# A change to a kernel

A Trainium2 kernel in raw Bass. Each change is traced through the code before it is run; then its result is given, and at the end why.

## The inputs

From the reference program:

~~~python
D_MODEL = 1024
BATCH = 1
SEQ = 512
DEPTH = 1
GRID_W = 64
CTX_LEN = 256
MIX_WIDTH = D_MODEL
POOL_WIDTH = MIX_WIDTH // 2
N_POOL_GROUPS = 4
POOL_GROUP_DIM = POOL_WIDTH // N_POOL_GROUPS
POOL_WINDOWS = (2, 4, 8, 16)
ATTN_WIDTH = MIX_WIDTH - POOL_WIDTH
N_HEADS = 8
HEAD_DIM = ATTN_WIDTH // N_HEADS
NA_KH = 8
NA_KW = 16
NA_QB = 16
NA_KB = 32
NA_NCB = GRID_W // NA_QB
D_FF = 4 * D_MODEL
N_MOD = 6
EPS = 1e-6
N_MEM = 256
MLA_HEADS = 4
QK_NOPE = 128
QK_ROPE = 64
QK_HEAD = QK_NOPE + QK_ROPE
V_HEAD = 128
Q_LORA = 384
KV_LORA = 256
ROPE_THETA = 10000.0
Q_BLOCK = 128
HG_HEADS = 4
HG_DK = 128
HG_DV = 128
HG_CHUNK = 64
MEM_HEADS = 4
MEM_HEAD_DIM = 128
MLA_WIDTH = MLA_HEADS * V_HEAD
HG_KWIDTH = HG_HEADS * HG_DK
HG_WIDTH = HG_HEADS * HG_DV
MEM_WIDTH = MEM_HEADS * MEM_HEAD_DIM
MIX_WIDTH_2 = MLA_WIDTH + HG_WIDTH + MEM_WIDTH
D_FF_2 = -(-8 * D_MODEL // (3 * 256)) * 256
IN_WIDTH = Q_LORA + KV_LORA + QK_ROPE + 2 * HG_KWIDTH + 2 * HG_WIDTH + MEM_WIDTH
def setup_inputs(seed=0):
    out = dict(first_inputs(seed))
    for name, value in second_inputs(seed + 1).items():
        if name != "x":
            out[name + "_2"] = value
    return out
def setup_inputs(seed=0):
    import zlib
    import numpy as np
    out = dict(_drawn_inputs(seed))
    spreads = {}
    factors = {'rpb': 8.0,
     'q_a_norm_2': 3.98,
     'mla_q_norm_2': 4.108,
     'mla_k_norm_2': 4.073,
     'hg_lb_logits_2': 8.0,
     'hg_out_norm_2': 4.307,
     'mem_q_norm_2': 3.57,
     'mla_out_norm_2': 3.622,
     'mem_out_norm_2': 3.83,
     'norm_ffn_2': 2.766}
    for name, (base, spread) in spreads.items():
        noise = np.random.default_rng([zlib.crc32(name.encode()), seed]).standard_normal(out[name].shape)
        drawn = base * np.exp(spread * noise) if base else spread * noise
        out[name] = __import__('jax').numpy.asarray(drawn.astype(out[name].dtype))
    for name, factor in factors.items():
        out[name] = (out[name] * factor).astype(out[name].dtype)
    return out
~~~

## The kernel

This version passes the check below. Parts that the changes do not touch are left out, as marked.

~~~python
import itertools
from collections import namedtuple
import numpy as np
import concourse.bass as bass
from concourse import mybir
F32 = mybir.dt.float32
F32R = mybir.dt.float32r
U8 = mybir.dt.uint8
I32 = mybir.dt.int32
ALU = mybir.AluOpType
ACT = mybir.ActivationFunctionType
AX = mybir.AxisListType.X
EPS = 1e-6
NEG = -1e30
NRAW = 4
NHL = 3
CB = 8
# ... lines 18 to 20 left out
    at = 0
# ... lines 22 to 30 left out
O_ID, O_PERM, O_NA, O_CAUSAL, O_INVF, NCST = 0, 128, 256, 1024, 1152, 1153
WIDE = {"w_in": (12, 16), "w_mem_kv_2": (4, 8), "w_in_2": (14, 18), "w_ukv_2": (4, 8)}
HALF = {"w_mlp_out": 16, "w_down_2": 11, "w_out_2": 4}
def plan_weights():
    plan = []
    def tile(name, m, ks, raw=False):
        plan.extend((name, k, m, raw) for k in ks)
    def wide(name, m0, ks):
        plan.extend((name, k, m0 + j, False) for k in ks for j in range(4))
    def group(tiles, ks):
        plan.extend((name, k, m, False) for k in ks for name, m in tiles)
    late = iter([(sec, k) for sec in range(2, 6) for k in range(8)])
    def mod_rows():
        sec, k = next(late)
        plan.extend(("w_mod", k, 8 * sec + j, True) for j in range(8))
# ... lines 46 to 61 stand in the diff
        tile("w_out", m, range(8))
    group([("w_mem_kv_2", m) for m in range(4)], range(8))
    wide("w_mem_kv_2", 4, range(8))
    for half in range(2):
        if half == 0:
            group([("w_mlp_in", m) for m in range(4)], range(8))
        for m in range(4 if half == 0 else 0, 16):
            tile("w_mlp_in", 16 * half + m, range(8))
        for m in range(8):
            if half == 0:
                mod_rows()
            tile("w_mlp_out", m, range(16 * half, 16 * half + 16))
    group([("w_in_2", m) for m in (10, 11, 12, 13)], range(8))
# ... lines 75 to 89 left out
    for half in range(2):
# ... lines 91 to 103 left out
def _wide(name, m):
    lo, hi = WIDE.get(name, (0, 0))
# ... lines 106 to 108 left out
    for at, b in enumerate(PLAN):
# ... lines 110 to 115 left out
    for at, b in enumerate(PLAN):
# ... lines 117 to 124 left out
PLACE, SPLIT, COUNT, RAISED, ROWS = _tables()
SPLIT_AT = list(SPLIT)
def done(name, k, m):
    return COUNT[PLACE[name, k, m]]
# ... lines 129 to 132 left out
def reach(name, k, m, chunks=NHL):
    n, c = number(name, k, m), PLACE[name, k, m] // CB
    return sum(SPLIT_AT[i] < c + NRAW for i in range(min(n + chunks, len(SPLIT))))
# ... lines 136 to 138 left out
    def wait_ge(self, sem, value):
        if value > self.met.get(sem.name, 0):
            self.engine.wait_ge(sem, value)
            self.met[sem.name] = value
SIGNALS = (
    "raw0 raw1 raw2 raw3 vec_in xq0_in xq1_in ident_in ctx_in cst_in pool_in xn_in bias0_in bias1_in vo_in mem_in "
# ... lines 145 to 151 stand in the diff
    "scores biased top expd recip scaled turned turned_sb weighed attended "
    "mix y y_sq m_sq k_mem v_mem post xt_sum "
    "mk_sq mk_n relu relu_sq y_half y_full lb_v lb_a "
    "post2 add2_v add2_g f_raw sig gate kk q_raw q_silu qk masks angle trig vt_a vt_v "
    "r0_mm r0_cp r0_px r0_v r0_ex r0_a r0_g r1_mm r1_cp r1_px r1_v r1_ex r1_a r1_g "
    "mq mq_sq mq_n gg om_n gg_silu gg_n "
    "lat qp qp_sq qp_g kg k_sq kg_g rope_mm rope qn qn_sq q_n kn kn_sq k_n col col_sb vl_mm vl_a vl_v "
    "mix2_hi mix2 part x2_s x2 ga silu_g gm gu x_out"
).split()
Signals = namedtuple("Signals", SIGNALS)
def before(**stages):
# ... lines 163 to 170 stand in the diff
REST = before(h1=4, hc=4, hm=4, h2=4)
LO = before(b=32, h3=8, lat=5, ml=4, h4=8, fb=22)
ROOTS = ("x ctx mem mix pre_mlp mk0 mk1 mk2 mk3 post_mlp h3 mq0 mq1 mq2 mq3 hg0 hg1 hg2 hg3 lq lk q0 q1 q2 q3 "
         "k0 k1 k2 k3 om ol ffn").split()
# ... lines 175 to 179 left out
def summed(name):
    return SUMMED.index(name) + 1
# ... lines 182 to 211 left out
    for half in range(2):
# ... lines 213 to 223 left out
    for half in range(2):
# ... lines 225 to 228 left out
BANK = _banks()
def build(nc, xt, xn, ctxt, memt, pos, wall, vec, cst, invc, hmask, rpbw, poolw, out):
    s = Signals(*[nc.alloc_semaphore(f"s_{n}") for n in SIGNALS])
    raw_in = (s.raw0, s.raw1, s.raw2, s.raw3)
    bias_in = (s.bias0_in, s.bias1_in)
    mask_in = (s.mask0_in, s.mask1_in)
    K = 1024
    base = 16512
    def at(name, offset, shape, dt=F32):
        return nc.alloc_sbuf_tensor_at(name, shape, dt, offset=base + offset)
    xT = at("xT", 0, [128, 8, 512])
    hH = at("hH", 16 * K, [128, 8, 512], F32R)
    hL = at("hL", 32 * K, [128, 8, 512], F32R)
    raw = [at("raw", (48 + 4 * i) * K, [128, CB * 128]) for i in range(NRAW)]
    wH = [at("wH", (64 + 4 * i) * K, [128, CB * 128], F32R) for i in range(NHL)]
    wL = [at("wL", (76 + 4 * i) * K, [128, CB * 128], F32R) for i in range(NHL)]
    tm = [at("tmp", (88 + 2 * i) * K, [128, 512]) for i in range(4)]
    rs = [at("rs", (96 + 2 * i) * K, [128, 512]) for i in range(2)]
    acc = [at("acc", (100 + 2 * i) * K, [128, 512]) for i in range(2)]
# ... lines 248 to 250 left out
    ones = at("ones", t0 + 5312, [128, 128])
    mod = at("mod", t0 + 5824, [128, 48, 2])
    coef = at("coef", t0 + 6208, [128, 5, 8])
# ... lines 254 to 256 left out
    R = t0 + 6656
# ... lines 258 to 261 left out
    hcH = at("hcH", R, [128, 8, 256], F32R)
    hcL = at("hcL", R + 8 * K, [128, 8, 256], F32R)
# ... lines 264 to 266 left out
    kT = at("kT", R + 32 * K, [128, 4, 512])
    kcT = at("kcT", R + 40 * K, [128, 4, 256])
    vO = at("vO", R + 44 * K, [128, 3, 512])
    vC = at("vC", R + 50 * K, [128, 2, 512])
# ... lines 271 to 277 stand in the diff
    bra = [at("bra", Q + 2880 * i, [128, 720]) for i in range(2)]
    bms = [at("bms", Q + 5760 + 3 * K * i, [128, 3, 256]) for i in range(2)]
    P1 = [at("P", Q + 11904 + 2 * K * i, [128, 512]) for i in range(3)]
    PT1 = [at("PTs", Q + 18048 + 2 * K * i, [128, 512]) for i in range(2)]
# ... lines 282 to 325 left out
    bank = [nc.alloc_psum_tensor(f"bank{i}", [128, 512], F32)[:, :] for i in range(8)]
    STAT = bank[7]
# ... lines 328 to 335 left out
    ident = cs[:, O_ID:O_ID + 128]
    perm = cs[:, O_PERM:O_PERM + 128]
    cc = vcs("cc")
# ... lines 339 to 353 left out
    def tensor_program():
        pe = Queue(nc.tensor)
        matmul, transpose = nc.tensor.matmul, nc.tensor.transpose
        freed = [None] * 8
        def claim(b):
            if freed[b]:
                pe.wait_ge(*freed[b])
            return bank[b]
        def weights(name, k, m, width=1):
# ... lines 363 to 365 left out
            lo, hi = p % CB * 128, (p % CB + width) * 128
# ... lines 367 to 371 left out
        def tile(name, m, ks, outs, part=None):
            for n, k in enumerate(ks):
                if part is not None and n not in part:
                    continue
                w_h, w_l, raise_ = weights(name, k, m)
                for o, x in outs:
                    x_h, x_l, sem, value = x(k)
                    pe.wait_ge(sem, value)
                    mm = products(o, w_h, w_l, x_h, x_l, n == 0, n == len(ks) - 1)
                if raise_:
                    mm.then_inc(s.product, 1)
        def group(tiles, ks, x, outs, beside=None):
            for n, k in enumerate(ks):
                x_h, x_l, sem, value = x(k)
                pe.wait_ge(sem, value)
                for (name, m), o in zip(tiles, outs):
                    w_h, w_l, raise_ = weights(name, k, m)
                    mm = products(o, w_h, w_l, x_h, x_l, n == 0, n == len(ks) - 1)
                    if raise_:
                        mm.then_inc(s.product, 1)
                if beside is not None:
                    beside(k)
        def rows(name, m0, ks, tokens, outs, beside=None):
            for n, k in enumerate(ks):
                w_h, w_l, raise_ = weights(name, k, m0, 4)
                for x, o in zip(tokens, outs):
# ... lines 398 to 401 left out
                    mm = matmul(o, x_l, w_h, start=False, stop=n == len(ks) - 1)
                if raise_:
                    mm.then_inc(s.product, 1)
                if beside is not None:
                    beside(k)
        def statistic(name, parts, n=512):
            o = claim(7)
            for i, (sq, lo, hi) in enumerate(parts):
                mm = matmul(o[:, 0:n], ones[lo:hi, :], sq, start=i == 0, stop=i == len(parts) - 1)
            mm.then_inc(s.summed, 1)
            freed[7] = s.root, logged(name)
        def scores(a, i, parts):
            o = claim(a.sc(i))
            for lhsT, rhs, c0, c1, first, last in parts:
                mm = matmul(o[:, c0:c1], lhsT, rhs, start=first, stop=last)
            mm.then_inc(s.scores, 1)
            freed[a.sc(i)] = s.expd, a.base + i + 1
        def turn(a, i):
            o = claim(a.pt(i))
            pe.wait_ge(s.scaled, a.base + i + 1)
            for c in range(0, a.w(i), 128):
                mm = transpose(o[:, c:c + 128], a.P[i % 3][:, c:c + 128], ident)
            mm.then_inc(s.turned, 1)
            freed[a.pt(i)] = s.turned_sb, a.base + i + 1
        def weigh(a, i, o, values):
            pe.wait_ge(s.turned_sb, a.base + i + 1)
            for n, v in enumerate(values):
                mm = matmul(o, v, a.PT[i % 2][:, 128 * n:128 * n + 128], start=n == 0, stop=n == len(values) - 1)
# ... lines 430 to 448 stand in the diff
            o = claim(7)
            pe.wait_ge(s.mod_acc, 8 * (sec - 1))
            for j in range(8):
# ... lines 452 to 486 stand in the diff
            freed[b] = s.k, 2 * (m - 8) + 1
            freed[b2] = s.k, 2 * (m - 8) + 2
            g = m - 8
            o = claim(b3)
            pe.wait_ge(s.pooled, POOL_STEPS[g])
            pe.wait_ge(s.pool_in, 32)
# ... lines 493 to 499 stand in the diff
                    for i in range(n)]
        outs = [claim(i) for i in range(6)]
        rows("w_in", 12, range(8), tokens(hH, hL, X1, 4) + tokens(hcH, hcL, XC, 2), outs, first_values)
# ... lines 503 to 526 left out
        for i in range(near.n + 3):
            if i < near.n:
                near_scores(i)
            if 0 <= i - 2 < near.n:
# ... lines 531 to 537 stand in the diff
        group([("w_out", m) for m in range(4)], range(8), MX, [claim(BANK["w_out", m]) for m in range(4)])
        for m in range(4):
            freed[BANK["w_out", m]] = s.y_sq, m + 1
        for m in range(4, 8):
            tile("w_out", m, range(8), [(claim(BANK["w_out", m]), MX)])
            freed[BANK["w_out", m]] = s.y_sq, m + 1
            if m == 5:
                pe.wait_ge(s.add_v, ADD_V.m + 7)
                statistic("mem", [(acc[1][:, 0:256], 0, 128)], 256)
        def XM(k):
            return hmH[:, k, :], hmL[:, k, :], s.rest_g if k % 2 else s.rest_v, REST.hm + k // 2 + 1
        def mixer_statistic(k):
            if k == 1:
                pe.wait_ge(s.add_g, ADD_G.y + 7)
# ... lines 552 to 556 left out
        outs = [claim(BANK["mem_v", i]) for i in range(2)]
        sums = claim(7)
        def residual_sums(k):
            pe.wait_ge(s.sq, SQ.xt + k + 1)
            matmul(sums, ones[:, :], tm[2 + k % 2][:, :], start=k == 0, stop=k == 7).then_inc(s.xt_sum, 1)
        rows("w_mem_kv_2", 4, range(8), tokens(hmH, hmL, XM, 2), outs, residual_sums)
        freed[7] = s.root, logged("pre_mlp")
# ... lines 564 to 567 left out
        for half in range(2):
# ... lines 569 to 593 left out
        group(fs, range(8), X3, [claim(BANK[t]) for t in fs])
# ... lines 595 to 609 left out
        def recurrence(which):
            ee, aa, px = EE[which], AA[which], PX[which]
            for n, h in enumerate((which, which + 2)):
                mm0, cp0, g0, v0, a0 = 11 * n, 8 * n, 10 * n, 5 * n, 3 * n
                def level(j, lhs, rhs):
                    b = next(ring)
                    o = claim(b)
                    for c in range(4):
                        d = slice(128 * c, 128 * c + 128)
                        mm = matmul(o[:, d], lhs[:, d], rhs[:, d], start=True, stop=True)
# ... lines 620 to 637 left out
                for c in range(3):
                    mm = transpose(o[:, 128 * c:128 * c + 128], ek[:, 128 * c:128 * c + 128], ident)
# ... lines 640 to 647 left out
                for c in range(3):
                    d = slice(128 * c, 128 * c + 128)
                    mm = matmul(o[:, d], ek[:, d], vt[:, c, 128 * h:128 * h + 128], start=True, stop=True)
# ... lines 651 to 657 left out
                for c in range(4):
                    d = slice(128 * c, 128 * c + 128)
                    mm = matmul(o[:, d], vt[:, c, 128 * h:128 * h + 128], aa[:, d], start=True, stop=c == 0)
                    if c:
                        mm = matmul(o[:, d], px[:, 0, 128 * (c - 1):128 * c], eq[:, d], start=False, stop=True)
# ... lines 663 to 690 left out
        def value_rows(n):
            outs = [claim(BANK["vl", 2 * n + i]) for i in range(2)]
            for k in range(2):
# ... lines 694 to 696 left out
                for i, o in enumerate(outs):
                    t = slice(256 * n + 128 * i, 256 * n + 128 * i + 128)
                    mm = products(o, x_h[:, t], x_l[:, t], w_h, w_l, k == 0, k == 1)
# ... lines 700 to 710 left out
        def dense(d):
# ... lines 712 to 729 left out
            elif d < 30:
                j = d - 28
                if j == 0:
                    o = claim(7)
                    pe.wait_ge(s.root, rooted("lk"))
                    for i in range(4):
                        mm = matmul(o[:, i:i + 1], rs[0][0:1, 128 * i:128 * i + 128], ones[0:1, 0:1], start=True,
# ... lines 737 to 824 left out
        for half in range(2):
# ... lines 826 to 845 left out
    def scalar_program():
# ... lines 847 to 849 left out
        held = [None] * 4
        def ahead(name, k, m, chunks=NHL):
            nonlocal split_n
            while split_n < reach(name, k, m, chunks):
                i = split_n
                c = SPLIT_AT[i]
                n = sum(b is not None for b in PLAN[c * CB:c * CB + CB]) * 128
                act.wait_ge(raw_in[c % NRAW], 16 * (c // NRAW + 1))
                if i >= NHL:
                    act.wait_ge(s.product, chunk_done(i - NHL))
                activation(wH[i % NHL][:, 0:n], raw[c % NRAW][:, 0:n], ACT.Copy).then_inc(s.w_hi, 1)
                split_n += 1
        def room(t):
            if held[t]:
                act.wait_ge(*held[t])
        def copy(dst, src, sem, scale=None):
            if scale is None:
                activation(dst, src, ACT.Copy).then_inc(sem, 1)
            else:
                activation(dst, src, ACT.Copy, scale=scale).then_inc(sem, 1)
        def root(name, features, dst, n=512, from_=None):
            if from_ is None:
                act.wait_ge(s.summed, summed(name))
            else:
                act.wait_ge(*from_)
            activation(dst[:, 0:n], STAT[:, 0:n], ACT.Ln, bias=eps[:, 0:1], scale=1.0 / features).then_inc(s.root, 1)
            act.wait_ge(s.root, logged(name))
            activation(dst[:, 0:n], dst[:, 0:n], ACT.Exp, scale=-0.5).then_inc(s.root, 1)
        def square(dst, src, sem):
            activation(dst, src, ACT.Square).then_inc(sem, 1)
        def exponent(a, i):
# ... lines 881 to 883 left out
            activation(a.P[i % 3][:, 0:w], bank[a.sc(i)][:, 0:w], ACT.Exp, bias=small[i % 6][:, 0:1], scale=a.scale,
# ... lines 885 to 888 left out
            act.wait_ge(s.weighed, max(a.base, g - 1))
            copy(a.PT[i % 2][:, 0:w], bank[a.pt(i)][:, 0:w], s.turned_sb)
        nc.scalar.dma_start(vecs[:, :], vec).then_inc(s.vec_in, 16)
# ... lines 892 to 947 stand in the diff
                g = m - 8
                act.wait_ge(s.pool_mm, g + 1)
                copy(up[:, g, 0:512], bank[BANK["pool", g]], s.pool_y, vc("pool_scale", g))
        for k in range(8):
            ahead("w_in", k, 12)
        act.wait_ge(s.product, done("w_in", 7, 15))
# ... lines 954 to 956 left out
        def near_out(i):
# ... lines 958 to 962 left out
            activation(tm[0][:, :].rearrange("p (r c) -> p c r", c=64),
                       bank[near.o(i)].rearrange("p (c r) -> p c r", r=8), ACT.Copy).then_inc(s.attended, 1)
            act.wait_ge(s.attended, n + 1)
            copy(hH[:, 4 + n, :], tm[0][:, :], s.hi)
        act.wait_ge(s.rest_g, REST.hc + 4)
# ... lines 968 to 980 left out
        def mixer_tile(m):
            ahead("w_out", 7, m)
            act.wait_ge(s.product, done("w_out", 7, m))
# ... lines 984 to 1033 left out
        for j in range(8):
            act.wait_ge(s.mult, MULT.h2 + j + 1)
            activation(hH[:, j, :], tm[j % 2][:, :], ACT.Identity, bias=mod[:, 24 + j, 0:1],
                       scale=coef[:, 3, j:j + 1]).then_inc(s.hi, 1)
# ... lines 1038 to 1053 left out
        for half in range(2):
# ... lines 1055 to 1354 left out
        for half in range(2):
# ... lines 1356 to 1369 left out
    def vector_program():
        dve = Queue(nc.vector)
        tt, ts, stt = nc.vector.tensor_tensor, nc.vector.tensor_scalar, nc.vector.scalar_tensor_tensor
        late_n = 0
        def rest(low, src, high, sem):
            tt(low, src, high.bitcast(F32), ALU.subtract).then_inc(sem, 1)
        def late_rows(n):
            nonlocal late_n
            for _ in range(n):
                k, c = late_n % 8, ROWS[16 + late_n]
                dve.wait_ge(raw_in[c % NRAW], 16 * (c // NRAW + 1))
                dve.wait_ge(s.silu_c, 1)
                ck = cc[:, 2 * k:2 * k + 1]
                if k == 0:
                    dve.wait_ge(s.mod_sum, late_n // 8)
                    ts(macc[:, :], raw[c % NRAW][:, :], ck, None, ALU.mult).then_inc(s.mod_acc, 1)
                else:
                    dve.wait_ge(s.mod_acc, late_n)
                    stt(out=macc[:, :], in0=raw[c % NRAW][:, :], scalar=ck, in1=macc[:, :], op0=ALU.mult,
                        op1=ALU.add).then_inc(s.mod_acc, 1)
                late_n += 1
        def late_vector(sec):
            dve.wait_ge(s.mod_sum, sec - 1)
            tt(mod[:, 8 * sec:8 * sec + 8, 0], STAT[:, 0:8], vcs("b_mod")[:, 8 * sec:8 * sec + 8],
               ALU.add).then_inc(s.mod_late, 1)
        def top(a, i):
            g, w = a.base + i, a.w(i)
            b, sm = bank[a.sc(i)], small[i % 6]
            nc.vector.tensor_reduce(sm[:, 0:1], b[:, 0:w], AX, ALU.max, negate=True).then_inc(
                s.biased if a.scale != 1.0 else s.top, 1)
        def normalize(a, i):
            g, w, sm = a.base + i, a.w(i), small[i % 6]
            dve.wait_ge(s.expd, g + 1)
            nc.vector.reciprocal(sm[:, 2:3], sm[:, 1:2]).then_inc(s.recip, 1)
            dve.wait_ge(s.recip, g + 1)
# ... lines 1405 to 1422 stand in the diff
                stt(out=coef[:, c, f0:f0 + 4], in0=mod[:, 8 + f0:12 + f0, c], scalar=1.0,
                    in1=vcs("g_pre_mix")[:, f0:f0 + 4], op0=ALU.add, op1=ALU.mult).then_inc(s.coef_a, 1)
        def first_norm(half):
            dve.wait_ge(s.coef_a, 2 * half + 2)
            for j in range(4 * half, 4 * half + 4):
                dve.wait_ge(s.x_scaled, j + 1)
                if j >= 2:
                    dve.wait_ge(s.rest_g if j % 2 else s.rest_v, REST.h1 + j // 2)
                t = tm[j % 2][:, :]
                ts(t, xq[:, j, :], coef[:, 0, j:j + 1], mod[:, j, 0:1], ALU.mult, ALU.add).then_inc(s.full, 1)
                if j % 2 == 0:
                    dve.wait_ge(s.hi, HI.h1 + j + 1)
                    dve.wait_ge(s.full, FULL.h1 + j + 1)
                    rest(hL[:, j, :], t, hH[:, j, :], s.rest_v)
        first_vectors(0)
        first_coefficients(0)
# ... lines 1439 to 1445 stand in the diff
        for j in range(1, 8):
            dve.wait_ge(s.sq, SQ.c + j + 1)
            if j > 1:
                dve.wait_ge(s.add_v, ADD_V.c + j - 1)
            tt(acc[1][:, 0:256], acc[1][:, 0:256], tm[2 + j % 2][:, 0:256], ALU.add).then_inc(s.add_v, 1)
        def window(g):
            w = (2, 4, 8, 16)[g]
            n = POOL_STEPS[g - 1] if g else 0
            src, length, step, i = up[:, g, :], 528, 1, 0
            dve.wait_ge(s.u, g + 1)
            dve.wait_ge(s.pad, 2)
            while step < w:
                o = pa[i % 2][:, 0:length - step]
                dve.wait_ge(s.pooled, n)
                tt(o, src[:, 0:length - step], src[:, step:length], ALU.add).then_inc(s.pooled, 1)
                src, length, step, i, n = pa[i % 2], length - step, 2 * step, i + 1, n + 1
            lo = w // 2
            dve.wait_ge(s.pooled, n)
            dve.wait_ge(s.pool_in, 32)
            tt(icn[:, g, :], src[:, 8 - lo:520 - lo], icn[:, g, :], ALU.mult).then_inc(s.pooled, 1)
            dve.wait_ge(s.pooled, n + 1)
            tt(icn[:, g, :], icn[:, g, :], up[:, g, 8:520], ALU.subtract).then_inc(s.pooled, 1)
        def context_norm(j0):
            def scale(j):
                dve.wait_ge(s.root, rooted("ctx"))
                if j >= 2:
                    dve.wait_ge(s.rest_g if j % 2 else s.rest_v, REST.hc + j // 2)
                tt(tm[j % 2][:, 0:256], xc[:, j, :], rs[1][:, 0:256], ALU.mult).then_inc(s.mult, 1)
            def shift(j):
                t = tm[j % 2][:, 0:256]
                dve.wait_ge(s.hi, HI.hc + j + 1)
                dve.wait_ge(s.mult, MULT.hc + j + 1)
                ts(t, t, coef[:, 1, j:j + 1], mod[:, j, 1:2], ALU.mult, ALU.add).then_inc(s.full, 1)
                if j % 2 == 0:
                    dve.wait_ge(s.full, FULL.hc + j + 1)
                    rest(hcL[:, j, :], t, hcH[:, j, :], s.rest_v)
            scale(j0)
            scale(j0 + 1)
# ... lines 1484 to 1500 stand in the diff
        nc.vector.tensor_copy(vC[:, 0, :], bank[4]).then_inc(s.v_v, 1)
        for i in range(near.n + 3):
            if i < near.n:
                h, nb = divmod(i, 4)
                o = bank[near.sc(i)][:, 0:256]
                dve.wait_ge(s.scores, i + 1)
                dve.wait_ge(s.bias, 3 * h + 3)
                tt(o, o, bms[h % 2][:, (0, 1, 1, 2)[nb], :], ALU.add).then_inc(s.biased, 1)
                dve.wait_ge(s.biased, i + 1)
# ... lines 1510 to 1518 stand in the diff
        stt(out=coef[:, 3, :], in0=mod[:, 32:40, 0], scalar=1.0, in1=vcs("g_pre_mlp"), op0=ALU.add,
            op1=ALU.mult).then_inc(s.coef_b, 1)
        for j in range(1, 8):
            dve.wait_ge(s.m_sq, j + 1)
            if j > 1:
                dve.wait_ge(s.add_v, ADD_V.m + j - 1)
            tt(acc[1][:, 0:256], acc[1][:, 0:256], tm[2 + j % 2][:, 0:256], ALU.add).then_inc(s.add_v, 1)
        dve.wait_ge(s.root, rooted("mem"))
        dve.wait_ge(s.mix, 8)
        for j in range(9):
            if j < 8:
                if j >= 2:
                    dve.wait_ge(s.rest_g if j % 2 else s.rest_v, REST.hm + j // 2)
                stt(out=tm[j % 2][:, 0:256], in0=xm[:, j, :], scalar=vc("norm_mem_2", j), in1=rs[0][:, 0:256],
                    op0=ALU.mult, op1=ALU.mult).then_inc(s.full, 1)
            if j and j % 2:
                dve.wait_ge(s.hi, HI.hm + j)
                dve.wait_ge(s.full, FULL.hm + j)
                rest(hmL[:, j - 1, :], tm[0][:, 0:256], hmH[:, j - 1, :], s.rest_v)
        dve.wait_ge(s.root, rooted("mix"))
        dve.wait_ge(s.coef_b, 2)
        dve.wait_ge(s.xn_in, 16)
        for j in range(8):
# ... lines 1542 to 1545 left out
            tt(xT[:, j, :], xT[:, j, :], y[:, j, :], ALU.add).then_inc(s.post, 1)
        dve.wait_ge(s.root, rooted("pre_mlp"))
        dve.wait_ge(s.rest_g, REST.hm + 4)
        for j in range(9):
            if j < 8:
                if j >= 2:
                    dve.wait_ge(s.rest_g if j % 2 else s.rest_v, REST.h2 + j // 2)
# ... lines 1553 to 1590 left out
        for half in range(2):
# ... lines 1592 to 1882 left out
        for half in range(2):
            for m in range(11 * half, 11 * half + 11):
                t = tm[m % 4][:, :]
                dve.wait_ge(s.product, done("w_gate_2", 7, m))
                if m >= 4:
                    dve.wait_ge(s.hi, HI.fb + m - 3)
                elif m >= 2:
                    dve.wait_ge(s.add_g, ADD_G.x2 + 10)
                tt(t, bank[BANK["w_gate_2", m]], rsx[:, :], ALU.mult).then_inc(s.ga, 1)
                dve.wait_ge(s.gm, m + 1)
                dve.wait_ge(s.product, done("w_up_2", 7, m))
                tt(t, t, bank[BANK["w_up_2", m]], ALU.mult).then_inc(s.gu, 1)
                dve.wait_ge(s.hi, HI.fb + m + 1)
                dve.wait_ge(s.gu, m + 1)
                rest(bl[m % 11], t, bh[m % 11], s.lo)
            for m in range(8):
                dve.wait_ge(s.product, done("w_down_2", 11 * half + 10, m))
                tt(xT[:, m, :], xT[:, m, :], bank[BANK["w_down_2", 8 * half + m]], ALU.add).then_inc(s.x_out, 1)
    def gpsimd_program():
        pool = Queue(nc.gpsimd)
        tt = nc.gpsimd.tensor_tensor
        split_n = 0
        def ahead(name, k, m, chunks=NHL):
            nonlocal split_n
            while split_n < reach(name, k, m, chunks):
                i = split_n
                c = SPLIT_AT[i]
                n = sum(b is not None for b in PLAN[c * CB:c * CB + CB]) * 128
                pool.wait_ge(s.w_hi, i + 1)
                tt(wL[i % NHL][:, 0:n], raw[c % NRAW][:, 0:n], wH[i % NHL][:, 0:n].bitcast(F32),
                   ALU.subtract).then_inc(s.w_lo, 1)
                split_n += 1
        def rest(low, src, high, sem):
            tt(low, src, high.bitcast(F32), ALU.subtract).then_inc(sem, 1)
# ... lines 1917 to 1947 stand in the diff
            pool.wait_ge(s.cst_in, 16)
            if h >= 2:
                pool.wait_ge(s.biased, 4 * (h - 1))
            for n, j0 in enumerate((16, 8, 0)):
                src = bra[h % 2][:, :].rearrange("p (j f) -> p j f", f=15)[:, 16 - j0:48 - j0, 0:8][:, ::-1, ::-1]
                tt(bms[h % 2][:, n, :].rearrange("p (j f) -> p j f", f=8), src,
                   cs[:, O_NA + 256 * n:O_NA + 256 * n + 256].rearrange("p (j f) -> p j f", f=8),
                   ALU.add).then_inc(s.bias, 1)
        pool.wait_ge(s.pool_mm, 4)
        bias(0)
        for k in range(8):
            ahead("w_in", k, 12)
        for i in range(near.n + 3):
            if i % 8 == 2 and i > 2:
                n = i // 8 - 1
                pool.wait_ge(s.hi, HI.mix + MIXED[4 + n])
# ... lines 1964 to 1968 left out
            if i % 4 == 1 and i < 16:
                g = i // 4
                pool.wait_ge(s.hi, HI.mix + MIXED[g])
# ... lines 1972 to 1975 left out
        for m in range(1, 8):
            ahead("w_out", 7, m)
            if m == 5:
                for j in (1, 3, 5, 7):
                    pool.wait_ge(s.hi, HI.hm + j + 1)
                    rest(hmL[:, j, :], tm[1][:, 0:256], hmH[:, j, :], s.rest_g)
            if m > 1:
                pool.wait_ge(s.add_g, ADD_G.y + m - 1)
# ... lines 1984 to 1992 left out
        for half in range(2):
# ... lines 1994 to 2113 left out
        for m in range(8):
            ahead("w_out_2", 3, m)
            if m:
                if m > 1:
                    pool.wait_ge(s.add_g, ADD_G.x2 + 3 + m - 1)
# ... lines 2119 to 2122 left out
        for half in range(2):
# ... lines 2124 to 2134 left out
    def sync_program():
        sp = Queue(nc.sync)
        mod_n = 0
        def bias_load(h):
            if h >= 2:
# ... lines 2140 to 2153 stand in the diff
                    for h in range(2):
                        nc.sync.dma_start(vO[64 * h:64 * h + 64, i, :],
# ... lines 2156 to 2167 stand in the diff
                    nc.sync.dma_start(tm[i][:, :], hmask[:, 4 * i:4 * i + 4, :].rearrange("p l t -> p (l t)")
                                      ).then_inc(mask_in[i], 16)
            if c >= NRAW:
                f = c - NRAW
                if f in SPLIT:
                    sp.wait_ge(s.w_lo, SPLIT[f] + 1)
                elif ROWS.index(f) < 16:
                    sp.wait_ge(s.mod_mm, ROWS.index(f) + 1)
                else:
                    sp.wait_ge(s.mod_acc, ROWS.index(f) - 15)
            nc.sync.dma_start(raw[c % NRAW][:, :], wall[c]).then_inc(raw_in[c % NRAW], 16)
# ... lines 2179 to 2220 left out
def _arrays(i):
# ... lines 2222 to 2234 left out
    for n, blk in enumerate(PLAN):
        if blk is not None:
            name, k, m, _ = blk
# ... lines 2238 to 2274 left out
~~~

## The check

Each version is built for the chip and then run in the instruction-level simulator with its race detector on. The run must end, and the outputs must be finite and agree with the reference within bounds. A version can fail by a data race, a semaphore race, a deadlock, NaN or inf, wrong values, a read of memory that it has not written, or a refusal by the build. The simulator fills memory that was never written with NaN and refuses most reads of bytes that still belong to an earlier tile.

## Change 1, to the kernel above

~~~diff
--- before.py
+++ after.py
@@ -46,16 +46,14 @@
     for half in range(2):
         for k in range(8):
             plan.extend(("w_mod", k, 8 * sec + 4 * half + j, True) for sec in range(2) for j in range(4))
-    group([("w_in", m) for m in range(4)], range(8))
-    for m in range(4, 12):
-        for _ in range(1 if m < 8 else 2):
+        group([("w_in", m) for m in range(6)], range(4 * half, 4 * half + 4))
+    for m in range(6, 12):
+        tile("w_in", m, range(8))
+        for _ in range((0, 0, 2, 4, 4, 6)[m - 6]):
             mod_rows()
-        tile("w_in", m, range(8))
     for k in range(0, 8, 2):
         wide("w_in", 12, range(k, k + 2))
         mod_rows()
-        mod_rows()
-    for _ in range(4):
         mod_rows()
     group([("w_out", m) for m in range(4)], range(8))
     for m in range(4, 8):
@@ -145,7 +143,7 @@
     "pos_in mask0_in mask1_in out_done "
     "w_hi w_lo product "
     "summed root "
-    "ones silu_c mod_mm mod_row mod_col mod_ab coef_a mod_acc mod_sum mod_late coef_b coef_c "
+    "ones sel silu_c mod_mm mod_row mod_col mod_ab coef_a mod_acc mod_sum mod_late coef_b coef_c "
     "sq add_v add_g hi mult full rest_v rest_g lo "
     "x_scaled "
     "u pad q k v_a v_v pooled pool_mm pool_y bias "
@@ -163,8 +161,8 @@
     n = [0, *itertools.accumulate(stages.values())]
     return namedtuple("Before", stages)(*n[:-1])
 SQ = before(x=8, c=8, xt=8, f=8, h3=8, lat=5, om=4, x2=12)
-ADD_V = before(c=7, m=7, h3=7)
-ADD_G = before(x=7, y=7, f=7, lat=3, om=3, x2=10)
+ADD_V = before(x=3, c=7, m=7, h3=7)
+ADD_G = before(x=3, y=7, f=7, lat=3, om=3, x2=10)
 HI = before(h1=8, hc=8, mix=8, hm=8, h2=8, b=32, h3=8, lat=5, ml=4, h4=8, fb=22)
 MULT = before(hc=8, h2=8)
 FULL = before(h1=8, hc=8, hm=8, h2=8)
@@ -271,7 +269,9 @@
     up = at("up", R + 54 * K, [128, 4, 528])
     Q = R + 54 * K + 8448
     xq = at("xq", Q, [128, 8, 512])
-    mrow = [at("mrow", Q + (16 + 4 * i) * K, [2, 1024]) for i in range(2)]
+    mrow = [at("mrow", Q + (16 + 2 * i) * K, [128, 512]) for i in range(2)]
+    cond = at("cond", Q + 20 * K, [128, 8, 32])
+    sel = at("sel", Q + 21 * K, [128, 4])
     pa = [at("pa", Q + 2112 * i, [128, 528]) for i in range(2)]
     icn = at("icn", Q + 4224, [128, 4, 512])
     pw = at("pw", Q + 4224 + 8 * K, [128, 4, 128])
@@ -430,19 +430,21 @@
             mm.then_inc(s.weighed, 1)
         def first_rows(n):
             half, k = divmod(n, 8)
-            pe.wait_ge(raw_in[n % NRAW], 16 * (n // NRAW + 1))
-            pe.wait_ge(s.silu_c, 1)
+            c = ROWS[n]
+            pe.wait_ge(raw_in[c % NRAW], 16 * (c // NRAW + 1))
+            pe.wait_ge(s.silu_c, 2)
+            pe.wait_ge(s.mod_row, half)
             for i in range(2):
-                mm = matmul(bank[2 * half + i][0:2, :], cc[:, 2 * k:2 * k + 2], raw[n % NRAW][:, 512 * i:512 * i + 512],
-                            start=k == 0, stop=k == 7)
+                g = 32 * (2 * i + k % 2)
+                mm = matmul(bank[6][g:g + 32, :], cond[:, k, :], raw[c % NRAW][:, 512 * i:512 * i + 512], start=k < 2,
+                            stop=k >= 6)
             mm.then_inc(s.mod_mm, 1)
         def first_columns(half):
             o = claim(7)
-            pe.wait_ge(s.ident_in, 16)
-            pe.wait_ge(s.mod_row, 2 * half + 2)
-            for j in range(8):
-                mm = matmul(o[:, 2 * j:2 * j + 2], mrow[half][:, 128 * j:128 * j + 128], ident[0:2, 0:2],
-                            start=True, stop=True)
+            pe.wait_ge(s.sel, 3)
+            pe.wait_ge(s.mod_row, half + 1)
+            for j in range(4):
+                mm = matmul(o[:, 4 * j:4 * j + 4], mrow[half][:, 128 * j:128 * j + 128], sel[:, :], start=True, stop=True)
             mm.then_inc(s.mod_col, 1)
             freed[7] = s.mod_ab, 2 * half + 2
         def late_columns(sec):
@@ -452,35 +454,39 @@
                 mm = matmul(o[:, j:j + 1], macc[:, 128 * j:128 * j + 128], ones[:, 0:1], start=True, stop=True)
             mm.then_inc(s.mod_sum, 1)
             freed[7] = s.mod_late, sec - 1
-        pe.wait_ge(s.ones, 2)
-        for n in range(10):
+        pe.wait_ge(s.ones, 3)
+        for n in range(6):
             first_rows(n)
-        freed[0:2] = [(s.mod_row, 1), (s.mod_row, 2)]
+        pe.wait_ge(s.add_g, ADD_G.x + 3)
+        pe.wait_ge(s.add_v, ADD_V.x + 3)
+        statistic("x", [(acc[0][:, :], 0, 128), (acc[1][:, :], 0, 128)])
+        first_rows(6)
+        first_rows(7)
         first_columns(0)
-        pe.wait_ge(s.add_g, ADD_G.x + 7)
-        statistic("x", [(acc[0][:, :], 0, 128)])
-        for n in range(10, 16):
-            first_rows(n)
-        freed[2:4] = [(s.mod_row, 3), (s.mod_row, 4)]
+        freed[6] = s.mod_row, 2
         def X1(k):
             return hH[:, k, :], hL[:, k, :], s.rest_g if k % 2 else s.rest_v, REST.h1 + k // 2 + 1
         def XC(k):
             return hcH[:, k, :], hcL[:, k, :], s.rest_g if k % 2 else s.rest_v, REST.hc + k // 2 + 1
-        def second_columns(k):
-            if k == 1:
+        def second_half(k):
+            if k < 2:
+                for n in range(8 + 4 * k, 12 + 4 * k):
+                    first_rows(n)
+            if k == 2:
                 first_columns(1)
-        us = [("w_in", m) for m in range(4)]
-        outs = [claim(BANK[t]) for t in us]
-        group(us, range(8), X1, outs, second_columns)
+            if k == 5:
+                pe.wait_ge(s.add_v, ADD_V.c + 7)
+                statistic("ctx", [(acc[1][:, 0:256], 0, 128)], 256)
+        first = [("w_in", m) for m in range(6)]
+        group(first, range(8), X1, [claim(BANK[t]) for t in first], second_half)
         for m in range(4):
             freed[BANK["w_in", m]] = s.u, m + 1
-        pe.wait_ge(s.add_v, ADD_V.c + 7)
-        statistic("ctx", [(acc[1][:, 0:256], 0, 128)], 256)
         for m in range(4, 8):
-            tile("w_in", m, range(8), [(claim(BANK["w_in", m]), X1)])
+            if m >= 6:
+                tile("w_in", m, range(8), [(claim(BANK["w_in", m]), X1)])
             freed[BANK["w_in", m]] = s.q, m - 3
         for m in range(8, 12):
-            if m == 9:
+            if m == 11:
                 late_columns(2)
             b, b2, b3 = BANK["w_in", m], BANK["ctx", m], BANK["pool", m - 8]
             tile("w_in", m, range(8), [(claim(b), X1), (claim(b2)[:, 0:256], XC)])
@@ -493,7 +499,7 @@
             matmul(o, pw[:, g, :], icn[:, g, :], start=True, stop=True).then_inc(s.pool_mm, 1)
             freed[b3] = s.pool_y, g + 1
         def first_values(k):
-            if k == 3:
+            if k == 1:
                 late_columns(3)
         def tokens(h_h, h_l, x, n):
             return [lambda k, i=i: (h_h[:, k, 128 * i:128 * i + 128], h_l[:, k, 128 * i:128 * i + 128], *x(k)[2:])
@@ -531,7 +537,7 @@
                 turn(near, i - 2)
             if 0 <= i - 3 < near.n:
                 near_values(i - 3)
-            if i == 28:
+            if i == 4:
                 late_columns(4)
         def MX(k):
             return hH[:, k, :], hL[:, k, :], s.mix, MIXED[k]
@@ -892,56 +898,69 @@
         nc.scalar.dma_start(xq[:, 0:4, :], xt[:, 0:4, :]).then_inc(s.xq0_in, 16)
         nc.scalar.dma_start(xq[:, 4:8, :], xt[:, 4:8, :]).then_inc(s.xq1_in, 16)
         nc.scalar.dma_start(cs[:, 0:O_NA], cst[:, 0:O_NA]).then_inc(s.ident_in, 16)
-        act.wait_ge(s.ones, 2)
+        act.wait_ge(s.ones, 3)
         act.wait_ge(s.vec_in, 16)
+        activation(cond[:, :, 0:2], cc.rearrange("p (k c) -> p k c", c=2), ACT.Silu).then_inc(s.silu_c, 1)
         activation(cc, cc, ACT.Silu).then_inc(s.silu_c, 1)
         nc.scalar.preload_act_table_set("natural_log_exp_and_others")
         for j in range(8):
             act.wait_ge(s.xq1_in if j >= 4 else s.xq0_in, 16)
-            if j == 0:
-                square(acc[0][:, :], xq[:, 0, :], s.sq)
+            if j < 2:
+                square(acc[j][:, :], xq[:, j, :], s.sq)
             else:
                 t = 2 + j % 2
                 room(t)
                 square(tm[t][:, :], xq[:, j, :], s.sq)
-                held[t] = s.add_g, ADD_G.x + j
+                held[t] = (s.add_v, ADD_V.x + j // 2) if j % 2 else (s.add_g, ADD_G.x + j // 2)
         root("x", 1024, rs[0])
-        def first_norm(half):
-            act.wait_ge(s.coef_a, 2 * half + 2)
-            for j in range(4 * half, 4 * half + 4):
-                act.wait_ge(s.x_scaled, j + 1)
-                activation(hH[:, j, :], xq[:, j, :], ACT.Identity, bias=mod[:, j, 0:1],
-                           scale=coef[:, 0, j:j + 1]).then_inc(s.hi, 1)
+        def first_norm(j):
+            act.wait_ge(s.coef_a, 2 * (j // 4) + 2)
+            act.wait_ge(s.x_scaled, j + 1)
+            activation(hH[:, j, :], xq[:, j, :], ACT.Identity, bias=mod[:, j, 0:1],
+                       scale=coef[:, 0, j:j + 1]).then_inc(s.hi, 1)
+        ahead("w_in", 0, 0, 1)
         first_norm(0)
-        ahead("w_in", 0, 0)
+        first_norm(1)
+        ahead("w_in", 0, 0, 2)
+        first_norm(2)
+        first_norm(3)
         nc.scalar.dma_start(xc, ctxt).then_inc(s.ctx_in, 16)
         nc.scalar.dma_start(cs[:, O_NA:], cst[:, O_NA:]).then_inc(s.cst_in, 16)
-        first_norm(1)
-        ahead("w_in", 7, 3)
+        ahead("w_in", 0, 0, 3)
         for j in range(8):
             act.wait_ge(s.ctx_in, 16)
             if j == 0:
+                act.wait_ge(s.summed, summed("x"))
                 square(acc[1][:, 0:256], xc[:, 0, :], s.sq)
             else:
                 t = 2 + j % 2
                 room(t)
                 square(tm[t][:, 0:256], xc[:, j, :], s.sq)
                 held[t] = s.add_v, ADD_V.c + j
+            if j == 3:
+                ahead("w_in", 4, 0, 1)
+        first_norm(4)
+        first_norm(5)
+        ahead("w_in", 4, 0, 2)
+        first_norm(6)
+        first_norm(7)
+        ahead("w_in", 4, 0, 3)
         root("ctx", 1024, rs[1], 256)
+        for j in range(8):
+            act.wait_ge(s.mult, MULT.hc + j + 1)
+            activation(hcH[:, j, :], tm[j % 2][:, 0:256], ACT.Identity, bias=mod[:, j, 1:2],
+                       scale=coef[:, 1, j:j + 1]).then_inc(s.hi, 1)
+        ahead("w_in", 7, 6, 2)
         act.wait_ge(s.pad, 2)
-        for m in range(4):
+        for m in range(12):
+            if m >= 6:
+                ahead("w_in", 7, m)
             act.wait_ge(s.product, done("w_in", 7, m))
-            activation(up[:, m, 8:520].rearrange("p (r c) -> p c r", c=64),
-                       bank[BANK["w_in", m]].rearrange("p (c r) -> p c r", r=8), ACT.Copy).then_inc(s.u, 1)
-        for m in range(4, 12):
-            ahead("w_in", 7, m)
-            act.wait_ge(s.product, done("w_in", 7, m))
-            if m < 8:
+            if m < 4:
+                activation(up[:, m, 8:520].rearrange("p (r c) -> p c r", c=64),
+                           bank[BANK["w_in", m]].rearrange("p (c r) -> p c r", r=8), ACT.Copy).then_inc(s.u, 1)
+            elif m < 8:
                 copy(qT[:, m - 4, :], bank[BANK["w_in", m]], s.q, 0.125)
-                for j in (2 * m - 8, 2 * m - 7):
-                    act.wait_ge(s.mult, MULT.hc + j + 1)
-                    activation(hcH[:, j, :], tm[j % 2][:, 0:256], ACT.Identity, bias=mod[:, j, 1:2],
-                               scale=coef[:, 1, j:j + 1]).then_inc(s.hi, 1)
             else:
                 copy(kT[:, m - 8, :], bank[BANK["w_in", m]], s.k)
                 copy(kcT[:, m - 8, :], bank[BANK["ctx", m]][:, 0:256], s.k)
@@ -1405,18 +1424,28 @@
             ts(a.P[i % 3][:, 0:w], a.P[i % 3][:, 0:w], sm[:, 2:3], None, ALU.mult).then_inc(s.scaled, 1)
         nc.vector.memset(ones[:, :], 1.0).then_inc(s.ones, 1)
         nc.vector.memset(eps[:, :], EPS).then_inc(s.ones, 1)
+        nc.vector.memset(cond[:, :, :], 0.0).then_inc(s.ones, 1)
+        for j in (3, 5, 7):
+            dve.wait_ge(s.sq, SQ.x + j + 1)
+            dve.wait_ge(s.add_v, ADD_V.x + j // 2 - 1)
+            tt(acc[1][:, :], acc[1][:, :], tm[3][:, :], ALU.add).then_inc(s.add_v, 1)
+        dve.wait_ge(s.ident_in, 16)
+        nc.vector.memset(sel[:, :], 0.0).then_inc(s.sel, 1)
+        dve.wait_ge(s.sel, 1)
+        for i in range(2):
+            g = slice(64 * i, 64 * i + 64)
+            tt(sel[g, 2 * i:2 * i + 2], ident[g, 64 * i:64 * i + 2], ident[g, 64 * i + 32:64 * i + 34],
+               ALU.add).then_inc(s.sel, 1)
         dve.wait_ge(s.vec_in, 16)
         def first_vectors(half):
             dve.wait_ge(s.mod_mm, 8 * half + 8)
-            for i in range(2):
-                nc.vector.tensor_copy(mrow[half][:, 512 * i:512 * i + 512],
-                                      bank[2 * half + i][0:2, :]).then_inc(s.mod_row, 1)
+            nc.vector.tensor_copy(mrow[half][:, :], bank[6]).then_inc(s.mod_row, 1)
         def first_coefficients(half):
             f0 = 4 * half
             dve.wait_ge(s.mod_col, half + 1)
             for sec in range(2):
                 tt(mod[:, 8 * sec + f0:8 * sec + f0 + 4, :],
-                   STAT[:, 8 * sec:8 * sec + 8].rearrange("p (j c) -> p j c", c=2),
+                   STAT[:, 0:16].rearrange("p (j s c) -> p j s c", s=2, c=2)[:, :, sec, :],
                    view(vcs("b_mod"), 8 * sec + f0, [[1, 4], [0, 2]]), ALU.add).then_inc(s.mod_ab, 1)
             dve.wait_ge(s.mod_ab, 2 * half + 2)
             for c in range(2):
@@ -1439,7 +1468,8 @@
         dve.wait_ge(s.root, rooted("x"))
         for j in range(8):
             tt(xq[:, j, :], xq[:, j, :], rs[0][:, :], ALU.mult).then_inc(s.x_scaled, 1)
-        first_norm(0)
+            if j == 3:
+                first_norm(0)
         first_vectors(1)
         first_coefficients(1)
         first_norm(1)
@@ -1484,17 +1514,19 @@
             shift(j0)
             shift(j0 + 1)
         dve.wait_ge(s.rest_g, REST.h1 + 4)
-        for m in range(4, 12):
-            late_rows(1 if m < 8 else 2)
-            if m < 8:
-                window(m - 4)
-                context_norm(2 * m - 8)
-            if m == 9:
-                late_vector(2)
-        for k in range(1, 8, 2):
-            late_rows(2)
-            if k == 3:
-                late_vector(3)
+        for j in range(0, 8, 2):
+            context_norm(j)
+        window(0)
+        window(1)
+        late_rows(2)
+        window(2)
+        late_rows(4)
+        window(3)
+        late_rows(2)
+        late_vector(2)
+        late_rows(8)
+        late_vector(3)
+        late_rows(8)
         dve.wait_ge(s.product, done("w_in", 7, 15))
         nc.vector.tensor_copy(vE[:, 0, :], bank[0]).then_inc(s.v_v, 1)
         nc.vector.tensor_copy(vE[:, 2, :], bank[2]).then_inc(s.v_v, 1)
@@ -1510,9 +1542,7 @@
                 top(near, i)
             if 0 <= i - 1 < near.n:
                 normalize(near, i - 1)
-            if i % 8 == 3 and i < 32:
-                late_rows(1)
-            if i == 28:
+            if i == 5:
                 late_vector(4)
         dve.wait_ge(s.mod_late, 3)
         tt(coef[:, 2, :], mod[:, 16:24, 0], vcs("g_post_mix"), ALU.mult).then_inc(s.coef_b, 1)
@@ -1917,31 +1947,36 @@
         def add_squares(sums, j, there, first):
             pool.wait_ge(there, first + j + 1)
             tt(sums, sums, tm[2 + j % 2][:, :], ALU.add).then_inc(s.add_g, 1)
-        for j in range(1, 8):
-            if j > 1:
-                pool.wait_ge(s.add_g, ADD_G.x + j - 1)
+        for j in (2, 4, 6):
+            if j > 2:
+                pool.wait_ge(s.add_g, ADD_G.x + j // 2 - 1)
             add_squares(acc[0][:, :], j, s.sq, SQ.x)
-        def first_norm(half):
-            for j in range(4 * half + 1, 4 * half + 4, 2):
-                pool.wait_ge(s.full, FULL.h1 + j + 1)
-                pool.wait_ge(s.hi, HI.h1 + j + 1)
-                rest(hL[:, j, :], tm[1][:, :], hH[:, j, :], s.rest_g)
-        first_norm(0)
-        ahead("w_in", 0, 0)
+        def first_norm(j):
+            pool.wait_ge(s.full, FULL.h1 + j + 1)
+            pool.wait_ge(s.hi, HI.h1 + j + 1)
+            rest(hL[:, j, :], tm[1][:, :], hH[:, j, :], s.rest_g)
+        ahead("w_in", 0, 0, 1)
         first_norm(1)
+        ahead("w_in", 0, 0, 2)
+        first_norm(3)
+        ahead("w_in", 0, 0, 3)
+        ahead("w_in", 4, 0, 1)
+        first_norm(5)
+        ahead("w_in", 4, 0, 2)
+        first_norm(7)
+        ahead("w_in", 4, 0, 3)
         pool.wait_ge(s.hi, HI.h1 + 8)
         pool.wait_ge(s.full, FULL.h1 + 8)
         nc.gpsimd.dma_start(pw[:, :, :], poolw).then_inc(s.pool_in, 16)
         nc.gpsimd.dma_start(icn[:, :, :], invc.partition_broadcast(128)).then_inc(s.pool_in, 16)
         nc.gpsimd.memset(up[:, :, 0:8], 0.0).then_inc(s.pad, 1)
         nc.gpsimd.memset(up[:, :, 520:528], 0.0).then_inc(s.pad, 1)
-        ahead("w_in", 7, 3)
-        for m in range(4, 12):
+        for j in (1, 3, 5, 7):
+            pool.wait_ge(s.full, FULL.hc + j + 1)
+            rest(hcL[:, j, :], tm[1][:, 0:256], hcH[:, j, :], s.rest_g)
+        ahead("w_in", 7, 6, 2)
+        for m in range(6, 12):
             ahead("w_in", 7, m)
-            if m < 8:
-                j = 2 * m - 7
-                pool.wait_ge(s.full, FULL.hc + j + 1)
-                rest(hcL[:, j, :], tm[1][:, 0:256], hcH[:, j, :], s.rest_g)
         nc.gpsimd.dma_start(xT[:, :, :], xn).then_inc(s.xn_in, 16)
         def bias(h):
             pool.wait_ge(bias_in[h % 2], 16 * (h // 2 + 1))
@@ -2140,14 +2175,14 @@
                 sp.wait_ge(s.bias, 3 * (h - 1))
             nc.sync.dma_start(bra[h % 2][:, :], rpbw[h]).then_inc(bias_in[h % 2], 16)
         first_v = PLACE["w_in", 0, 12] // CB
-        late_mod = ROWS[16 + 20:16 + 24]
+        first_out = PLACE["w_out", 0, 0] // CB
         h_f = PLACE["w_in_2", 0, 10] // CB
         for c in range(NCHUNK):
             if c == first_v + NRAW:
                 sp.wait_ge(s.pool_mm, 4)
                 bias_load(0)
                 bias_load(1)
-            if c == late_mod[0] + NRAW:
+            if c == first_out:
                 sp.wait_ge(s.v_a, 2)
                 sp.wait_ge(s.v_v, 2)
                 for i in range(3):
@@ -2156,12 +2191,9 @@
                                           vE[64 - 64 * h:128 - 64 * h, i + h, :]).then_inc(s.vo_in, 16)
                 bias_load(2)
                 bias_load(3)
-            if c == late_mod[1] + NRAW:
-                bias_load(4)
-                bias_load(5)
-            if c == late_mod[2] + NRAW:
-                bias_load(6)
-                bias_load(7)
+            if c == first_out + NRAW:
+                for h in range(4, 8):
+                    bias_load(h)
             if c == h_f + NRAW:
                 sp.wait_ge(s.lo, LO.b + 32)
                 for i in range(2):
~~~

### Trace

**Step 1, hunks in order.**
- Plan: `w_mod` half 0 (8 chunks), `w_in` m 0..5 for k 0..3 (24 blocks, 3 chunks), then the same for half 1. The late rows move.
- SIGNALS gains `sel`. ADD_V gains `x=3`, and ADD_G.x drops from 7 to 3.
- SBUF: `mrow` becomes [128, 512] at Q+16K and Q+18K. `cond` is at Q+20K and `sel` at Q+21K.
- PE: `first_rows` writes bank 6 by quadrant, and `first_columns` contracts with `sel`. The statistics move, and group `first` takes six tiles with `second_half` beside it.
- PE: `late_columns` move to m==11, k==1 and i==4.
- ACT: two Silus. Squares for x alternate between `add_v` and `add_g`. Norms 4..7 move behind the ctx squares, and hc moves ahead of the tile copies.
- DVE: squares of x added into `acc[1]`, `sel` built, `mrow` copies, `first_norm(0)` inside the x loop, hc and windows reordered, late rows regrouped.
- Pool: even squares only, norms and splits interleaved, hc rests earlier.
- SP: points of the `vO` and bias loads move.

**Step 2, bank 6 accumulation.** For k=0, i=0 and 1 give g=0 and 64; for k=1, g=32 and 96. `start=k < 2` therefore opens each of the four quadrants once, and k=2..7 accumulate. Does one start clear another's bits? By the Trainium skill's PSUM page, first_mm clears the bank only in the quadrants written, so the four groups are independent. `cond` is zero beyond two columns (memset, `ones` 3; ACT waits for 3), so all 32 rows are finite. Half 1 waits `mod_row` 1 before overwriting. This holds.

**Step 3, sel and the column sums.** `sel[64i + {0,1}, 2i + {0,1}]` and `sel[64i + 32 + {0,1}, ...]` become 1. The product adds even and odd k for section i into column 4j + 2i + c. `"p (j s c) -> p j s c"` with `[:, :, sec, :]` reads exactly that. The two adds wait `sel` 1, and PE waits 3. DVE's `ident_in` wait stands before the adds, so PE's later transposes are ordered through `s.sel`.

**Step 4, silu_c.** `late_rows` still waits `silu_c` 1, which now announces only `cond`; `cc` is written at 2. Is DVE's read of `cc` unordered? DVE passes `first_vectors(0)`, which waits `mod_mm` 8, and PE waited `silu_c` 2 before each of those. That orders it.

**Step 5, squares of x.** ACT: j=0 and j=1 write `acc[0]` and `acc[1]`; j=2 uses tm2 and j=3 uses tm3. `held[2]` becomes add_g 1, `held[3]` add_v 1. j=4 waits add_g 1 (Pool's j=2 add); j=5 waits add_v 1 (DVE's j=3 add). The last are add_g 3 and add_v 3. PE waits both before `statistic("x", ...)`. DVE's loop stands before its `vec_in` wait and needs only the squares. It proceeds.

**Step 6, bank 7 and bank 6 claims.** Bank 7 goes: x statistic, columns 0 (waits the Ln of x), columns 1 (mod_ab 2), ctx (mod_ab 4), late 2 (Ln of ctx). Each wait is on an earlier user. The BANK numbers of `w_in` 4 and 5 are in lines left out, so whether either is bank 6 is not judged.

**Step 7, raw slots.** Chunks 0..7 are mod, 8..10 `w_in`, 11..18 mod, 19..21 `w_in`. Chunk 12 needs w_lo 1, chunk 14 needs w_lo 3, and chunk 15 needs mod_mm 9. ACT's three first splits use slots 0..2 without a product wait. PE needs k=0 of the group, then rows 8..11 (chunks 11..14), then k=1, then rows 12..15. ACT reaches `ahead("w_in", 0, 0, 3)` after norms 0..3, so these can run if nothing else holds ACT.

**Step 8, ACT after norm 3.** The order is now: norms 0..3, third split, ctx squares j=0..7, then `first_norm(4)` to `first_norm(7)`. Run the ctx loop.
- j=0: waits `summed("x")`, writes `acc[1]`.
- j=1: t=3; room waits add_v 3, already met. `held[t] = s.add_v, ADD_V.c + j` sets `held[3]` to ADD_V.c+1 = 4.
- j=2: t=2; room waits add_g 3, met. `held[2]` becomes 5.
- j=3: t=3; room waits add_v 4.

Who raises add_v from 3 to 4? It is DVE's ctx loop, `tt(acc[1][:, 0:256], acc[1][:, 0:256], tm[2 + j % 2][:, 0:256], ALU.add).then_inc(s.add_v, 1)` at j=1.

**Step 9, where DVE stands.** Its order after `rooted("x")`: the x_scaled loop with `first_norm(0)` at j==3, then `first_vectors(1)`, `first_coefficients(1)`, `first_norm(1)`, and only then `for j in range(1, 8):` with the ctx adds. The hunk at 1439 ends with the context line `first_norm(1)`, and the ctx loop follows directly. Can `first_norm(1)` finish while ACT is held? Its first trip is j=4, even: the `ts` runs, then `dve.wait_ge(s.hi, HI.h1 + j + 1)` waits hi 5. The four `first_norm` calls ACT has passed gave hi 4. Hi 5 comes from ACT's `first_norm(4)`, behind the ctx loop.

So ACT at ctx j=3 waits for add_v 4, DVE waits for hi 5 before it raises add_v 4, and ACT raises hi 5 only after ctx j=7. Could another increment meet either? add_v's x stage gives only 3, and the next increment belongs to the ctx loop itself. A `then_inc(s.hi, ...)` in another place on ACT comes later in its stream, and the printed Pool, PE and DVE code before this point raises no hi. Before the change, both halves of the norm stood ahead of the ctx squares on ACT, which is why no cycle existed then.

**Step 10, does anything earlier break the cycle or fail first?** DVE reaches `first_norm(1)` if coefficients 1 come: PE needs rows 8..15, with chunks 11..18 released by mod_mm and the three splits, and `w_in` k=0 and k=1 with hL ready from DVE and Pool. Pool runs its split and rest in the ACT order (`ahead` 1, norm 1, `ahead` 2, norm 3, `ahead` 3), then waits at `ahead("w_in", 4, 0, 1)` for w_hi 4. That wait also depends on ACT's later trip, since the split stands after the square at j=3. If DVE were held earlier instead, the hang would remain, because the ctx adds still come later.

**Step 11, the rest briefly.** `mrow`, `cond` and `sel` lie above `xq` (16K) and below Q+22K; their later overlap with `PT1` is reached only long after. The DVE additions take both inputs from the same quadrant (`ident[g, ...]`). Operands of `cond[:, :, 0:2]` are legal fp32 views.

**Step 12, weighing.** The cycle between ACT's `room(3)` at ctx j=3 and DVE's `first_norm(1)` at j=4 is certain on every schedule, as both streams are in order and each wait has a single source. No earlier race or bad value was found in the printed lines. The forecast is that the run stops early with engines waiting on each other.

Verdict before the run: it deadlocks (chance of passing: 3 in 100).

### Result

The version deadlocked.

~~~text
DeadlockException: Deadlock detected!
simulate(): machine quiescent with 7 timeline(s) still parked — deadlock:
  Core 0: ACT waits for DVE, DVE waits for ACT.
  Core 0: ACT is stuck at I-7538 (Activation, kernel.py:885): s_add_v (Sem139) is 3 and must be >= 4. DVE I-9421 (TensorTensor, kernel.py:1480) would add 1, but comes 10 instructions after I-9406, where DVE is stuck; 20 more instructions would add to it.
  Core 0: DVE is stuck at I-9406 (EventSemaphore, just before kernel.py:1394): s_hi (Sem141) is 4 and must be >= 5. ACT I-7552 (Activation, kernel.py:919) would add 1, but comes 8 instructions after I-7538, where ACT is stuck; 114 more instructions would add to it.
  Core 0: SP is stuck at I-221 (DMACopy, kernel.py:2210): s_w_lo (Sem121) is 3 and must be >= 4. PL I-11389 (TensorTensor, kernel.py:1942) would add 1, but PL is stuck at it; 201 more instructions would add to it.
  Core 0: PL is stuck at I-11389 (TensorTensor, kernel.py:1942): s_w_hi (Sem120) is 3 and must be >= 4. ACT I-7541 (Activation, kernel.py:866) would add 1, but comes 2 instructions after I-7538, where ACT is stuck; 201 more instructions would add to it.
  Core 0: PE is stuck at I-870 (EventSemaphore, just before kernel.py:369): s_rest_v (Sem144) is 2 and must be >= 3. DVE I-9407 (TensorTensor, kernel.py:1394) would add 1, but comes 1 instruction after I-9406, where DVE is stuck; 13 more instructions would add to it.
~~~

## Trying a fix

Steps 8 and 9 found this fault. ACT, parked at I-7538 on `s_add_v` 3 of 4, is `room(3)` at ctx j=3; DVE, parked at I-9406 on `s_hi` 4 of 5, is `first_norm(1)` at j=4. PE, PL and SP only wait behind those two. The repair can let DVE raise `add_v` 4 before it needs hi 5. Moving DVE's ctx adds ahead of `first_vectors(1)` keeps the early squares on ACT.

~~~diff
--- before.py
+++ after.py
@@ -1471,7 +1471,4 @@
             if j == 3:
                 first_norm(0)
-        first_vectors(1)
-        first_coefficients(1)
-        first_norm(1)
         for j in range(1, 8):
             dve.wait_ge(s.sq, SQ.c + j + 1)
@@ -1479,4 +1476,7 @@
                 dve.wait_ge(s.add_v, ADD_V.c + j - 1)
             tt(acc[1][:, 0:256], acc[1][:, 0:256], tm[2 + j % 2][:, 0:256], ALU.add).then_inc(s.add_v, 1)
+        first_vectors(1)
+        first_coefficients(1)
+        first_norm(1)
         def window(g):
             w = (2, 4, 8, 16)[g]
~~~

DVE now answers each ctx square before it waits for hi 5. The split after j=3 needs `mod_mm` 13 and the product of chunk 8; PE gives both by k=1, before `first_columns(1)` waits for `mod_row` 2, so no new cycle appears. Counts and space stay unchanged. The later order of late rows, windows and bias loads has not run yet and may hide a second fault, partly in lines left out; a pass is still more likely. Chance of passing: 77 in 100.

The patched version deadlocked.

~~~text
DeadlockException: Deadlock detected!
simulate(): machine quiescent with 57 timeline(s) still parked — deadlock:
  core 0 I-11440: parked on SemWait { wait: SyncWait { sync_type: semaphore, id: 120, ant_name: Some("s_w_hi"), wait_mode: sem_ge_imm, wait_value: Some(17), wait_reg: None }, receive_overhead_ns: 35 }
  core 0 I-11442: parked on DeviceAcquire { device: Engine { engine: Pool, component: WAIT_STAGE }, role: OTHER, parts: DeviceParts { mask: 65535, mode: 0 } }
  core 0 I-11443: parked on DeviceAcquire { device: Engine { engine: Pool, component: WAIT_STAGE }, role: OTHER, parts: DeviceParts { mask: 65535, mode: 0 } }
  core 0 I-11444: parked on DeviceAcquire { device: Engine { engine: Pool, component: WAIT_STAGE }, role: OTHER, parts: DeviceParts { mask: 65535, mode: 0 } }
[cut]
~~~

### A second try, on top of the first

The first fault is gone: PL now waits for `s_w_hi` 17, where it had stopped at 4, so another one that it hid shows. The message is cut; ACT's and SP's places are recounted. In the new plan the last wide chunk is 53 (split 15), its rows are 54 and 55, and `first_out` is 56, split 16. `ahead("w_in", 6, 12)` takes every split below 53 + 4, thus 56, on ACT too. SP holds chunk 56 at `c == first_out` for `v_a` and `v_v`, yet ACT stands before its product wait and its share of these copies. Cutting the four last rows moved `first_out` from 7 to 3 chunks behind that wide chunk. The repair can load 56 before SP's wait. Holding 57 instead does that, and no split before the values reaches 57.

~~~diff
--- before.py
+++ after.py
@@ -2183,5 +2183,5 @@
                 bias_load(0)
                 bias_load(1)
-            if c == first_out:
+            if c == first_out + 1:
                 sp.wait_ge(s.v_a, 2)
                 sp.wait_ge(s.v_v, 2)
~~~

Chunk 56 needs only `mod_acc` for row chunk 52, which DVE raises before its value copies, and split 16 needs the product of split 13, which PE gives at k=3. The `vO` and bias loads still precede chunk 57, and the loads for heads 4 to 7 stay at chunk 60. The risks are the near loop's order and its left-out splits, and races not yet reached; they leave a pass likelier than not. Chance of passing: 79 in 100.

The patched version passed the check.

The pass confirms both cures together; the load hunk was not tested alone, and the patched version was not run on a chip. The early context squares stay. Given up is an overlap: `first_vectors(1)`, the second coefficients and the last four norms now follow all seven context adds on DVE. Chunk 56 loads without the `v_a` and `v_v` waits; `vO` still loads before 57. The near loop's left-out splits, named as a risk, did not block it.

## Why change 1 failed

The rule comes from the code: a wait must not depend on an increment queued behind it through another engine. Before the change, both halves of the norm preceded the context squares on ACT, so hi 5 came without any context add.

The second fault has its own rule: a look-ahead must not take in a chunk whose load is held for work that the same engine does after the look-ahead. `reach` counts splits below `c + NRAW`. In the earlier plan `first_out` lay outside that window of four for every call before the values, so the same hold in `sync_program` was harmless. The second run's message as printed shows only Pool's wait on `s_w_hi` 17; the places of ACT and SP are recounted from the code, with `number` and `_tables` left out, and the pass after the load hunk fits them.

The skill's PSUM page calls the ScalarE and VectorE queues strict FIFO, so a chip would hang on the first fault too; not run there.

The trace in hindsight. Steps 8 and 9 decided the first fault, and the message confirms both waits, 4 and 5, and both counts, 3 and 4. Step 10's Pool wait on w_hi 4 is confirmed as well.

Step 1 is false in "ADD_G.x drops from 7 to 3": `before` gives offsets, so `ADD_G.x` is 0 in both versions; the stage's count falls from 7 to 3. It is also false that the point of the `vO` load moves: `late_mod[0] + NRAW` was already the chunk `first_out`, 56 in both plans. The loads for heads 2 and 3 stay with it. Those for heads 0 and 1 move with `first_v` from chunk 44 to 48, and those for heads 4 to 7 move from 57 and 58 to 60. Step 10 is short in "`w_in` k=0 and k=1": `first_columns(1)` follows the k=2 products, so k=2 is needed too. Step 11 names only `PT1`, but the third `P` tile, Q+16000 to Q+18048, also overlaps `mrow[0]` from Q+16384.

The trace missed the second fault. Step 7 stopped at chunk 21 and did not compare the hold at chunk 56 with what `ahead("w_in", 6, 12)` reaches. The patched version's pass shows no race over the overlaps of step 11 and no block from the banks that step 6 left open.

To carry over. When work is moved behind a loop on one in-order engine, check each buffer-reuse wait in that loop: find the engine that releases the buffer, and see whether anything earlier in its stream waits for the moved work. When a load plan is shortened, recount which chunks each look-ahead reaches, and whether any of those loads is held for later work.
